# A change to a kernel

A Trainium2 kernel in raw Bass. Each change is traced through the code before it is run; then its result is given, and at the end why.

## The inputs

From the reference program:

~~~python
D_MODEL = 1024
BATCH = 1
SEQ = 256
DEPTH = 2
HEAD_DIM = 64
BLOCK = 128
LRU_WIDTH = D_MODEL // 2
LRU_BLOCKS = 8
LRU_BLOCK = LRU_WIDTH // LRU_BLOCKS
CONV_WIDTH = 4
LRU_C = 8.0
FOX_HEADS = (D_MODEL // 2) // HEAD_DIM
DIL_HEADS = (D_MODEL // 2) // HEAD_DIM
DIL_PATTERN = ((128, 1), (512, 4), (2048, 16))
SWA_Q_HEADS = (D_MODEL // 2) // HEAD_DIM
SWA_KV_HEADS = 2
SWA_WINDOW = 128
MEM_LEN = 256
XA_HEADS = 4
XA_HEAD_DIM = D_MODEL // XA_HEADS
D_FF = 4 * D_MODEL
ROPE_THETA = 10000.0
EPS = 1e-6
N_EVEN = (DEPTH + 1) // 2
N_ODD = DEPTH // 2
FOX_W = FOX_HEADS * HEAD_DIM
DIL_W = DIL_HEADS * HEAD_DIM
SWA_QW = SWA_Q_HEADS * HEAD_DIM
SWA_KW = SWA_KV_HEADS * HEAD_DIM
AB_IN = 2 * LRU_WIDTH + 3 * FOX_W + FOX_HEADS
AB_MIX = LRU_WIDTH + FOX_W
CD_IN = 3 * DIL_W + SWA_QW + 2 * SWA_KW
CD_MIX = DIL_W + SWA_QW
DEPTH_2 = 1
GRID_W = 64
N_Q_HEADS = 8
N_KV_HEADS = 2
ATTN_WIDTH = N_Q_HEADS * HEAD_DIM
KV_WIDTH = N_KV_HEADS * HEAD_DIM
Q_BLOCK = 128
DN_HEADS = 8
def setup_inputs(seed=0):
    out = dict(first_inputs(seed))
    for name, value in second_inputs(seed + 1).items():
        if name != "x":
            out[name + "_2"] = value
    return out
def setup_inputs(seed=0):
    import zlib
    import numpy as np
    out = dict(_drawn_inputs(seed))
    spreads = {}
    factors = {'lru_b_a': 8.0,
     'lru_b_i': 3.425,
     'cd_sink': 8.0,
     'xa_norm': 3.073,
     'b_ada_2': 5.005,
     'norm1_w_2': 3.358,
     'q_norm_w_2': 8.0,
     'k_norm_w_2': 8.0,
     'dn_norm_w_2': 7.719,
     'norm2_w_2': 3.332}
    for name, (base, spread) in spreads.items():
        noise = np.random.default_rng([zlib.crc32(name.encode()), seed]).standard_normal(out[name].shape)
        drawn = base * np.exp(spread * noise) if base else spread * noise
        out[name] = __import__('jax').numpy.asarray(drawn.astype(out[name].dtype))
    for name, factor in factors.items():
        out[name] = (out[name] * factor).astype(out[name].dtype)
    return out
~~~

## The kernel

This version passes the check below. Parts that the changes do not touch are left out, as marked.

~~~python
import math
from contextlib import ExitStack
import numpy as np
import concourse.bass as bass
from concourse import mybir
F32 = mybir.dt.float32
ALU = mybir.AluOpType
ACT = mybir.ActivationFunctionType
AX = mybir.AxisListType
P = 128
S = 256
D = 1024
DC = D // P
TT = S // P
# ... lines 15 to 17 left out
NE = 16
CAP = 2 * S // NE
EG = P // CAP
NG = NE // EG
# ... lines 22 to 26 left out
COLS = {}
# ... lines 28 to 36 left out
CONS = {}
NCON = 0
for _name, _n in (("ones", P), ("eps", 1), ("ident", P), ("rot2", P),
# ... lines 40 to 44 left out
def constants():
    c = np.zeros((P, NCON), np.float32)
    def put(name, a):
        at, n = CONS[name]
        a = np.asarray(a, np.float32).reshape(a.shape[0], -1)
        c[:a.shape[0], at:at + n] = a
    i = np.arange(P)
    put("ident", np.eye(P))
    put("ones", np.ones((P, P)))
# ... lines 54 to 87 left out
    put("slot", np.broadcast_to(np.arange(CAP), (P, CAP)))
# ... lines 89 to 133 left out
def program(nc, a, out, plan):
    ctx = ExitStack()
    with ctx:
        def sb(name, n):
            return ctx.enter_context(nc.sbuf_tensor(name, [P, n], F32))
        def sem(name):
            return ctx.enter_context(nc.semaphore(name))
        ring = sb("ring", SLOTS * UNIT)
        xTt, hTt, side = sb("xT", DC * S), sb("hT", DC * S), sb("side", 2080)
        cols, cons, small_w = sb("cols", NCOL), sb("cons", NCON), sb("small_w", 64 + 256 + 128)
        arena, lru_w_, rtp = sb("arena", 13104), sb("lru_w", 1024), sb("root_pairs", 1024)
        more, rt, rs, sml = sb("more", 1280), sb("root", S), sb("rstd", S), sb("sml", 760)
        pb = ctx.enter_context(nc.psum_tensor("pb", [P, 8, 512], F32))
        def view(t, at, *shape):
            v = t[:, at:at + math.prod(shape)]
# ... lines 149 to 153 left out
        def col(name, i=0, n=1):
            at = COLS[name][0] + i
            return cols[:, at:at + n]
        def con(name, *shape):
            return view(cons, CONS[name][0], *(shape or (CONS[name][1],)))
        ident, ones, eps = con("ident"), con("ones"), con("eps")
# ... lines 160 to 162 left out
        w_f, w_ba, w_rt = view(small_w, 0, DC, 8), view(small_w, 64, DC, 32), view(small_w, 320, DC, NE)
        xT, hT, memT = view(xTt, 0, DC, S), view(hTt, 0, DC, S), view(side, 0, DC, S)
# ... lines 165 to 202 left out
        rw = [more[0:NE, S * i:S * (i + 1)] for i in range(4)]
# ... lines 204 to 213 left out
        nmx, den, es, mxr = small(2, 2), small(2, 2), small(2, 2), small(2, 2)
        csil, modc, g1s, g2s, wq8, hgt1 = small(8), small(48), small(8), small(8), small(1), small(8)
        beta, gl, gct, ekd = small(2, NE), small(2, NE), small(2, NE), small(2, NE)
        sp_a = [small(2, NE) for _ in range(4)]
        alog = small(NE)
        betaF, betaS = small(2, 4, 2), small(2, 4, 2)
        aff, selc, raff = small(2, NE), small(2, NE), small(2)
        top8, warm, eps2, gg, spare = small(8), small(1), small(1), small(8), small(4)
# ... lines 222 to 237 left out
        def slot_ap(u):
# ... lines 239 to 241 left out
            t, at = slot_at(slot_of[u])
            if u >= NDENSE:
                return [t[:, at + i * UNIT // 2:at + (i + 1) * UNIT // 2] for i in range(2)]
            return t[:, at:at + (nr // P) * ncol].rearrange("p (c n) -> p c n", n=ncol)
        ESLOT = [ASLOT, TSLOT, SLOTS, R1, SLOTS + 1, LSLOT, R0, GSLOT, SPLIT]
        for e in range(NE):
            for j in range(NU):
                units.append((a["w_experts"][NU * e + j], D, 512))
                slot_of.append(ESLOT[(NU * e + j) % len(ESLOT)])
        nth = [slot_of[:u + 1].count(slot_of[u]) for u in range(len(units))]
        sga, sgd = view(ring, GSLOT * UNIT, DC, S), view(ring, GSLOT * UNIT + DC * S, DC, S)
        loaded = [sem(f"slot_loaded{i}") for i in range(SLOTS + 3)]
        filled = [sem(f"bank_filled{i}") for i in range(8)]
        freed = [sem(f"bank_freed{i}") for i in range(8)]
        small_w_in, filler_ready = sem("small_weights_loaded"), sem("filler_rows")
# ... lines 257 to 262 stand in the diff
        sum_ready, raw_ready = sem("squares_summed"), sem("raw_rows")
        mn_ready = sem("mem_normed")
        pads, uc_ready, gin_ready, gth_ready = sem("pads_zeroed"), sem("u_convolved"), sem("gelu_inner"), sem("gelu_tanh")
        hb_ready, ly_ready, la_ready = sem("half_biases"), sem("lru_exponent"), sem("lru_decay")
        lw_ready, lx_ready, lru_out = sem("lru_ratio"), sem("lru_root"), sem("lru_out")
        sp_abs, sp_exp, f_ready = sem("softplus_abs"), sem("softplus_exp"), sem("forget_cumulated")
        rot_ready = sem("rotated")
        mx_ready, p_ready, pn_ready, pt_ready = sem("row_max"), sem("probs_raw"), sem("probs_scaled"), sem("probs_turned")
        hid_ready = sem("mlp_squared")
        c_tanh, c_ready, ada_ready = sem("c_tanh"), sem("c_silu"), sem("modulation_rows_summed")
        cin_ready, cv_ready, cvt_ready, cvs_ready = sem("conv_in"), sem("convolved"), sem("conv_tanh"), sem("conv_silu")
        l2_sq, l2_ready = sem("head_squares"), sem("head_normed")
        ba_th, g_ready, gc_ready, gx_ready = sem("beta_tanh"), sem("log_decay"), sem("cumulated"), sem("decay_rate")
        dd_ready, dec_ready, er_ready = sem("decay_diff"), sem("decay_exp"), sem("decay_row_exp")
        kg_ready, kd_ready, ekd_ready, ekx_ready = sem("decayed_kq"), sem("decayed_k_rows"), sem("tile_decay"), sem("tile_exp")
        dn_ready, dzt_ready = sem("delta_gated"), sem("dz_tanh")
        mg_ready = sem("merged")
        rt_mx, rt_e, aff_ready = sem("router_max"), sem("router_exp"), sem("affinity")
        sel_ready, P_ready, PG_ready = sem("selection"), sem("one_hot"), sem("one_hot_gated")
        eth_ready, eg_ready, hg_ready = sem("expert_tanh"), sem("expert_gate"), sem("expert_hidden")
        fin_out = sem("result_chunks")
        dve_step, act_step = sem("dve_step"), sem("act_step")
        blocks_out, blocks_in, inv_out = sem("blocks_stored"), sem("blocks_loaded"), sem("inverses_stored")
        tc_in, tt_in, t64_in = sem("small_inverses_loaded"), sem("diagonals_loaded"), sem("wide_inverses_loaded")
        one_ready, tt_zero, t64_zero, solved = sem("identity"), sem("diagonals_zeroed"), sem("wide_zeroed"), sem("solved")
        inv_ready, s_zero = sem("head_roots_inverted"), sem("states_zeroed")
# ... lines 289 to 308 left out
        def wide_sum(k):
            return wsum[2][:, k, :] if k < 3 else rs[:, :]
        NORMS = ("ab", "mem", "xa0", "mlp0", "cd", "xa1", "mlp1", "final", "n1", "n2")
        SUMMED = ("mem", "xa0", "mlp0", "cd", "xa1", "mlp1", "final")
        FOLDED = ("mlp0", "cd", "mlp1")
        def raw(k):
            return (lru_w_, rtp)[k // 4][:, S * (k % 4):S * (k % 4) + S]
# ... lines 316 to 321 left out
        def copied(eng, *names):
            for name in names:
                b, _, use = fillings[name]
                eng.wait_ge(freed[b], use)
# ... lines 326 to 335 left out
        def _(pe):
            at, bank, hs = [0], [0], [0]
            def fill(name, b=None):
                if b is None:
                    b = bank[0]
                    bank[0] = (b + 1) % 4
                if taken[b]:
                    pe.wait_ge(freed[b], taken[b])
                taken[b] += 1
                fillings[name] = (b, None, taken[b])
                return pb[:, b, :]
            def mark(ins, name, complete=True, u=None):
                b, _, use = fillings[name]
                marks[b] += 1
                ins.then_inc(filled[b], 1)
                if complete:
                    fillings[name] = (b, marks[b], use)
                if u is not None:
                    unit_read[u] = (b, marks[b])
            def take():
                while at[0] in ada_units:
                    at[0] += 1
                u = at[0]
                at[0] += 1
                pe.wait_ge(loaded[slot_of[u]], landed(u))
                return slot_ap(u), u
            def mm(o, l, r, st, sp):
                return nc.tensor.matmul(o, l, r, start=st, stop=sp)
# ... lines 364 to 367 left out
            def columns(tag, rhs, kc=DC, ready=None, middle=None, banks=(None, None), order=None):
                w, u = take()
                nt = w.shape[2] // P
                for b in range(0, nt, 2):
                    ps = fill(f"{tag}{b // 2}", banks[b // 2])
                    for j in range(2):
                        for i, k in enumerate(order or range(kc)):
                            if ready is not None and b == 0 and j == 0:
                                ready(i)
# ... lines 377 to 381 left out
            def raw_columns(tag, norm_tag):
                base = 8 * FOLDED.index(norm_tag)
                columns(tag, raw, ready=lambda i: pe.wait_ge(raw_ready, base + i + 1), middle=norm_tag,
                        order=FINISHED if norm_tag == "cd" else None)
            def norm_of_sum(tag, squares_=sq, b=None):
                ps = fill(f"norm_{tag}", b)
                pe.wait_ge(sum_ready, SUMMED.index(tag) + 1)
                mark(mm(ps[:, 0:S], ones, squares_[:, 0, :], True, True), f"norm_{tag}")
            def rows(tag, lhs, w, u, c0, n):
                for t in range(TT):
# ... lines 392 to 395 left out
                    mark(last, f"{tag}{t}", u=u if t == TT - 1 else None)
            def twice(tag, w):
                for g in range(2):
                    ps = fill(f"{tag}{g}")
                    for k in range(DC):
                        last = mm(ps[:, 0:S], w[:, k, g * P:(g + 1) * P], hT[:, k, :], k == 0, k == DC - 1)
                    mark(last, f"{tag}{g}")
            def norm(tag, sq=sq):
                ps = fill(f"norm_{tag}")
                for c in range(DC):
                    pe.wait_ge(norm_sq, 8 * NORMS.index(tag) + c + 1)
                    last = mm(ps[:, 0:S], ones, sq[:, c, :], c == 0, c == DC - 1)
                mark(last, f"norm_{tag}")
            gate_unit = [None, None]
            def gates(n, part, parts, b=None):
# ... lines 411 to 415 left out
                for m in range(2 * DC * part // parts, 2 * DC * (part + 1) // parts):
                    j, k = divmod(m, DC)
                    c = 2 * (n % 2) + j
                    last = mm(ps[:, j * S:(j + 1) * S], w[:, k, c * P:(c + 1) * P], hT[:, k, :], k == 0, k == DC - 1)
# ... lines 420 to 455 left out
            def paired(items, ready, between):
                def scores(item):
                    stage, p = item
                    if p == 0:
                        ready[stage]()
                    ps = [fill(f"s{first(item) + e}", 4 + e) for e in range(2)]
                    last = [None, None]
                    for qb in range(2):
# ... lines 464 to 468 left out
                        if stage == "fox":
                            for e in range(2):
                                at_ = HD * e + 2 * p + e
                                pick = ident[half(e), at_:at_ + 1].broadcast_to([HD, P])
# ... lines 473 to 509 left out
            def attention(stage, ready, between=None):
# ... lines 511 to 618 left out
            ready = chunk_wait(h_ready)
# ... lines 620 to 647 left out
            def cross(layer):
                columns(f"xk{layer}_0_", raw, ready=lambda k: pe.wait_ge(mn_ready, 9 * layer + k + 1), banks=(5, 6))
# ... lines 650 to 677 left out
                ready = chunk_wait(h_ready)
# ... lines 679 to 696 left out
            def mlp(layer):
                raw_columns(f"up{layer}_0_", f"mlp{layer}")
                ready = chunk_wait(h_ready)
# ... lines 700 to 704 left out
                for i in range(8):
# ... lines 706 to 735 left out
                    if i in (5, 7):
                        for f in (2, 3, 0, 1):
                            ps = fill(f"dn{layer}_{i // 4 - (i == 5)}_{f}", f)
                            for t in range(TT):
# ... lines 740 to 744 left out
            ready = chunk_wait(h_ready)
            def turned(*rs):
                for r in rs:
# ... lines 748 to 752 left out
            columns("cd_kc", hT, ready=ready)
            turned(0, 1)
            w, u = take()
            rows("cd_vc", hT, w, u, 0, 512)
            turned(2, 3)
            columns("cd_qd", hT)
# ... lines 759 to 761 left out
            rows("cd_vd", hT, w, u, 2 * P, P)
# ... lines 763 to 777 left out
            mm(sums[0][:, 0:S], ones, sq[:, 0, :], True, False)
            mm(sums[1][:, 0:S], ones, raw(0), True, False)
            mm(sums[1][:, 0:S], epsm, sq[:, 0, :], False, False)
            pe.wait_ge(norm_sq, 8 * NORMS.index("final") + 16)
            mm(sums[1][:, 0:S], ones, raw(FINISHED[7]), False, False)
            mark(mm(sums[1][:, 0:S], epsm, sq[:, FINISHED[7], :], False, True), "norm_n1")
            mark(mm(sums[0][:, 0:S], ones, sq[:, FINISHED[7], :], False, True), "norm_final")
            ready = chunk_wait(h_ready)
            ps = fill("ba")
            for t in range(TT):
                for k in range(DC):
                    if t == 0:
                        ready(k)
                    last = mm(ps[:, 32 * t:32 * t + 32], hT[:, k, t * P:(t + 1) * P], w_ba[:, k, :], k == 0, k == DC - 1)
            mark(last, "ba")
            columns("dk", hT)
            columns("dq", hT)
            columns("aq", hT)
            pe.wait_ge(g_ready, 1)
            ps = fill("gc")
            for t in range(TT):
                for d in range(2):
                    mm(ps[:, 16 * t + 8 * d:16 * t + 8 * d + 8], cum[:, d, :], gl[:, t, 8 * d:8 * d + 8], True, True)
                last = mm(ps[:, 32 + 16 * t:48 + 16 * t], ones, gl[:, t, :], True, True)
# ... lines 802 to 808 left out
            def head_spread(tag, order, inverse, count, b=None):
                pe.wait_ge(inv_ready, count)
                for r in order:
                    ps = fill(f"{tag}{r}", None if b is None else b + r)
                    for j in range(2):
                        c = 2 * (2 * r + j)
                        for i in range(2):
                            last = mm(ps[half(i), j * S:(j + 1) * S], ident[0:16, c + i:c + i + 1].broadcast_to([16, HD]),
# ... lines 817 to 822 left out
            head_spread("l2", (2, 3, 0, 1), rs[0:16, :], 1)
            rows("av", hT, w, u, 2 * P, P)
            def triangle(h):
                r, c = half(h), h // 2
                ps = fill(f"kk{h}", 4 + 2 * (h % 2))
                for t in range(TT):
# ... lines 829 to 833 left out
                for d in range(2):
                    for t in range(TT):
                        j = 2 * d + t
                        last = mm(ps[:, j * P:(j + 1) * P],
                                  gl[:, t, 8 * d + h:8 * d + h + 1].broadcast_to([P, P]), cum[:, d, :], True, True)
                mark(last, f"gr{h}")
            copied(pe, *(f"l2{r}" for r in range(4)))
            for i, tag in enumerate(("dv", "dz")):
                w, u = take()
                for c in range(4):
# ... lines 844 to 847 left out
                    for k in range(DC):
                        last = mm(ps[:, j * S:(j + 1) * S], w[:, k, c * P:(c + 1) * P], hT[:, k, :], k == 0, k == DC - 1)
# ... lines 850 to 865 left out
            for i in range(2):
                for t in range(TT):
# ... lines 868 to 872 left out
            def one(b, rows_, at, n, l, r):
                return mm(pb[rows_, b, at:at + n], l, r, True, True)
# ... lines 875 to 929 left out
            copied(pe, *(f"tok{i}{t}" for i in range(2) for t in range(TT)))
# ... lines 931 to 958 left out
            for b in range(2):
                ps = [fill(f"do{e}{b}", (0, 6)[e] + b) for e in range(2)]
                for c in (2 * b, 2 * b + 1):
                    for t in range(TT):
# ... lines 963 to 974 left out
            for b in range(4):
                ps = fill(f"au{b}")
                for j in range(2):
                    for k in range(4):
                        last = mm(ps[:, j * S:(j + 1) * S], w[:, k, (2 * b + j) * P:(2 * b + j + 1) * P], gaT[:, k, :], k == 0, k == 3)
                mark(last, f"au{b}", u=u if b == 3 else None)
                if b == 0:
# ... lines 982 to 987 stand in the diff
                ps = fill(f"du{b}")
                for j in range(2):
                    for k in range(4):
                        last = mm(ps[:, j * S:(j + 1) * S], w[:, k, (2 * b + j) * P:(2 * b + j + 1) * P], dnT[:, k, :], k == 0, k == 3)
                mark(last, f"du{b}", u=u if b == 3 else None)
            columns("wo0_", sga, ready=lambda k: pe.wait_ge(mg_ready, k // 2 + 1))
            columns("wo1_", sga)
            norm("n2")
# ... lines 996 to 1006 stand in the diff
                    for c in range(4):
                        last = nc.tensor.transpose(ps[:, c * P:(c + 1) * P], hT[:, 4 * i + c, t * P:(t + 1) * P], ident)
                    mark(last, f"h2_{t}{i}")
            pe.wait_ge(aff_ready, 1)
            ps = fill("affT")
            for t in range(TT):
                last = nc.tensor.transpose(ps[0:NE, t * P:(t + 1) * P], aff[:, t, :], ident)
# ... lines 1014 to 1019 left out
            for t in range(TT):
                last = nc.tensor.transpose(ps[:, 16 * t:16 * t + 16], rw[2][:, t * P:(t + 1) * P], ident[0:NE, 0:NE])
# ... lines 1022 to 1024 left out
            def gather(g, i, b=None):
                ps = fill(f"xe{g}{i}", b)
                for c in range(4):
                    for t in range(TT):
# ... lines 1029 to 1035 left out
            for e in range(NE):
                gate_up(e)
                turn_gates(e)
                if e % EG < 2 and e < NE - EG:
# ... lines 1040 to 1043 left out
        def full(eng, name):
            b, m, _ = fillings[name]
            eng.wait_ge(filled[b], m)
            return pb[:, b, :], freed[b]
# ... lines 1048 to 1052 left out
        def _(sp):
# ... lines 1054 to 1077 left out
            sp.dma_start(xT, a["xT"].rearrange("(c p) t -> p c t", p=P)).then_inc(x_in, 16)
            sp.wait_ge(x_in, 16)
            for u in range(len(units)):
# ... lines 1081 to 1093 left out
                if u == NDENSE + ESLOT.index(SPLIT):
                    full(sp, "norm_n2")
# ... lines 1096 to 1104 left out
                t, at = slot_at(slot_of[u])
                n = nr // P * ncol
                sp.dma_start(t[:, at:at + n], w[:, 0:n]).then_inc(loaded[slot_of[u]], 16)
# ... lines 1108 to 1111 left out
            for c in range(4):
                sp.wait_ge(fin_out, c + 1)
                sp.dma_start(out.rearrange("(c p) t -> p c t", p=P)[:, 2 * c:2 * c + 2, :],
                             xT[:, 2 * c:2 * c + 2, :]).then_inc(out_sent, 16)
            sp.wait_ge(out_sent, 64)
        @block.gpsimd
        def _(pool):
# ... lines 1119 to 1122 left out
            for c in range(DC):
                nc.gpsimd.tensor_scalar(raw(c), memT[:, c, :], col("mem_norm1", c), None, ALU.mult).then_inc(mn_ready, 1)
# ... lines 1125 to 1151 left out
            for d in range(2):
                ins = nc.gpsimd.tensor_tensor(d_kd[:, d, :, :], ktok[:, d, :].rearrange("p (h x) -> p h x", h=8),
                                              ekd[:, d, 8 * d:8 * d + 8].unsqueeze(2).broadcast_to([P, 8, HD]), ALU.mult)
# ... lines 1155 to 1158 left out
        def _(act):
            def fn(o, i, f, **kw):
                return nc.scalar.activation(o, i, f, **kw)
# ... lines 1162 to 1175 left out
                    fn(dst[:, c, :], src[:, c, :], ACT.Square).then_inc(norm_sq, 1)
            def pair_squares(tag):
                for i in range(4):
                    copied(act, f"{tag}{i // 2}_{i % 2}")
                    fn(sq[:, 2 * i:2 * i + 2, :], xT[:, 2 * i:2 * i + 2, :], ACT.Square).then_inc(norm_sq, 2)
            def root(tag):
                ps, free = full(act, f"norm_{tag}")
                fn(rt[:, :], ps[:, 0:S], ACT.Sqrt, scale=1.0 / D, bias=eps).then_inc(free, 1)
# ... lines 1184 to 1191 stand in the diff
            def residual(tag):
                return [f"{tag}{c // 4}_{c % 4 // 2}" for c in range(DC)]
            pcount = [0]
            def gates(n):
                ps, free = full(act, f"sg{n // 2}_{n % 2}")
                dst = (sga, sgd)[n // 4]
                fn(dst[:, 2 * (n % 4):2 * (n % 4) + 2, :], pairs(ps), ACT.Tanh, scale=0.5).then_inc(free, 1)
            def paired(items, out_of, more_=None):
                def exps(item):
                    stage, p = item
                    for e in range(2):
                        n = first(item) + e
                        act.wait_ge(mx_ready, n + 1)
                        for qb in range(2):
                            row = pr2[:, n % 4, qb, 0:P if qb == 0 else S]
                            ins = fn(row, row, ACT.Exp, bias=nmx[:, e, qb:qb + 1], accum_out=den[:, e, qb:qb + 1])
                        if stage == "swa":
                            ins = fn(es[:, e, :], nmx[:, e, :], ACT.Exp, bias=col("sink", 2 * p + e))
# ... lines 1210 to 1222 left out
            def attention(stage, out_of):
                h0, heads, wide = FIRST_HEAD[stage], HEADS[stage], stage in WIDE
                def exps(h):
# ... lines 1226 to 1229 left out
                    for qb in range(2):
                        ins = fn(pr[:, e, qb, :], pairs(ps)[:, qb, :], ACT.Exp, bias=nmx[:, e, qb:qb + 1],
                                 accum_out=den[:, e, qb:qb + 1])
# ... lines 1233 to 1250 left out
            squares(xT)
# ... lines 1252 to 1254 left out
            fn(sp_t[1], sp_t[0], ACT.Exp, scale=-1.0).then_inc(sp_exp, 1)
# ... lines 1256 to 1260 left out
            fn(fz[1], fz[0], ACT.Exp, scale=-1.0).then_inc(sp_exp, 1)
# ... lines 1262 to 1264 left out
            for c in range(4):
                ps, free = full(act, f"lr{c}")
                fn(l_r[:, c, :], ps[:, 0:S], ACT.Tanh, scale=0.5, bias=hba[:, c:c + 1])
                fn(l_i[:, c, :], ps[:, S:2 * S], ACT.Tanh, scale=0.5, bias=hbi[:, c:c + 1]).then_inc(free, 1)
# ... lines 1269 to 1272 left out
            fn(l_a, l_r, ACT.Exp, scale=-1.0)
# ... lines 1274 to 1277 left out
            fn(warm, eps, ACT.Exp)
            for i in range(2):
                copy(f"ab_k{i}", kT[:, 2 * i:2 * i + 2, :], pairs)
            for t in range(TT):
                copy(f"ab_v{t}", vt[:, t, 0:512])
            def mem_squares(i):
                if i in (1, 2):
                    act.wait_ge(mem_in, 16)
                    c = 4 * i - 4
                    fn(hT[:, c:c + 4, :], memT[:, c:c + 4, :], ACT.Square).then_inc(norm_sq, 4)
# ... lines 1288 to 1304 left out
            def mlp(layer):
# ... lines 1306 to 1310 left out
                for i in range(2):
# ... lines 1312 to 1317 left out
                    for c in FINISHED[4 * i:4 * i + 4]:
                        copied(act, f"dn{layer}_{c // 4}_{c % 4}")
                        if layer == 0:
                            fn(sq[:, c, :], xT[:, c, :], ACT.Square).then_inc(norm_sq, 1)
                        else:
                            fn(sq[:, c, :], xT[:, c, :], ACT.Square)
                            fn(raw(c), xT[:, c, :], ACT.Square, scale=col("final_norm", c)).then_inc(norm_sq, 2)
# ... lines 1325 to 1329 left out
            for t in range(TT):
# ... lines 1331 to 1335 left out
            for t in range(TT):
# ... lines 1337 to 1341 left out
            fn(rt[:, :], ps[:, 0:S], ACT.Sqrt, scale=1.0 / D, bias=eps2).then_inc(free, 1)
            ps, free = full(act, "norm_final")
            fn(raw(1), ps[:, 0:S], ACT.Sqrt, scale=1.0 / D, bias=eps).then_inc(free, 1)
            shift(0)
            def head_squares(dst, src_):
                fn(dst, src_, ACT.Square).then_inc(l2_sq, 1)
            def head_root(tag, dst, scale):
                ps, free = full(act, f"{tag}_sum")
                fn(dst, ps[0:16, 0:S], ACT.Sqrt, scale=scale, bias=eps[0:16, :]).then_inc(free, 1)
# ... lines 1351 to 1354 left out
            fn(beta, ps[:, 0:64].rearrange("p (t n) -> p t n", t=2)[:, :, 0:NE], ACT.Tanh, scale=0.5).then_inc(ba_th, 1)
# ... lines 1356 to 1359 left out
            fn(sp_a[1], sp_a[0], ACT.Exp, scale=-1.0).then_inc(sp_exp, 1)
            fn(alog, col("a_log", 0, NE), ACT.Exp).then_inc(sp_exp, 1)
# ... lines 1362 to 1376 left out
            head_root("l2", rt[0:16, :], 0.25)
# ... lines 1378 to 1382 left out
            fn(ekd, ekd, ACT.Exp).then_inc(ekx_ready, 1)
            for t in range(TT):
                copy(f"av{t}", gv[:, t, :], lambda ps: ps[:, 0:P])
            for h in range(8):
# ... lines 1387 to 1390 left out
                fn(two, two, ACT.Exp).then_inc(dec_ready, 1)
                for d in range(2):
                    ins = fn(d_qg[r, 2 * c + d, :], fours(ps)[r, 2 * d + second(d), :], ACT.Exp)
# ... lines 1394 to 1406 left out
            for t in range(TT):
                copy(f"tok0{t}", ktok[:, t, :])
            for t in range(TT):
# ... lines 1410 to 1426 left out
            for e in range(2):
                copy(f"st{e}", d_S[half(e), e, :, :], lambda ps: ps[half(e), :].rearrange("p (n x) -> p n x", n=8))
            for b in range(2):
                for e in range(2):
                    copy(f"do{e}{b}", d_o[half(e), 2 * b:2 * b + 2, :], lambda ps: pairs(ps[half(e), :]))
            for r in range(2):
                copied(act, f"do0{r}", f"do1{r}")
                head_squares(osq[:, 2 * r:2 * r + 2, :], d_o[:, 2 * r:2 * r + 2, :])
# ... lines 1435 to 1448 stand in the diff
            copy("xe00", xe[:, 0, 0:4, :], fours)
            for e in range(NE):
                ps, _ = full(act, f"gu{e}")
                fn(tg[:, e % 2, :], ps[:, 0:S], ACT.Tanh, scale=0.5).then_inc(eth_ready, 1)
                copy(f"pg{e}", PGq[:, e % 2, :], lambda ps: ps[:, 0:S])
                if e % EG < 2 and e < NE - EG:
                    g, i = 1 + e // EG, e % EG
                    copy(f"xe{g}{i}", xe[:, g % 2, 4 * i:4 * i + 4, :], fours)
# ... lines 1457 to 1459 left out
        def _(dve):
# ... lines 1461 to 1466 left out
            def invert(tag):
                copied(dve, f"norm_{tag}")
                link(V.reciprocal(rs[:, :], rt[:, :]))
            def by_rstd(n):
                return rs[:, :].unsqueeze(1).broadcast_to([P, n, S])
            def norm(tag, gain, dst=None, signal=None):
                invert(tag)
                for c in range(DC):
                    V.scalar_tensor_tensor((hT if dst is None else dst)[:, c, :], xT[:, c, :], gain(c), rs[:, :],
                                           ALU.mult, ALU.mult).then_inc(h_ready if signal is None else signal, 1)
            def shifted_norm(tag, gain):
                invert(tag)
                for c in range(DC):
                    V.scalar_tensor_tensor(hT[:, c, :], xT[:, c, :], gain[:, c:c + 1], rs[:, :], ALU.mult, ALU.mult
                                           ).then_inc(hs_ready, 1)
            def add(tag, gain=None):
                for i in range(4):
                    name = f"{tag}{i // 2}_{i % 2}"
                    ps, free = full(dve, name)
                    V.tensor_tensor(xT[:, 2 * i:2 * i + 2, :], xT[:, 2 * i:2 * i + 2, :], pairs(ps), ALU.add).then_inc(free, 1)
                    if gain is not None:
                        copied(dve, name)
                        for c in (2 * i, 2 * i + 1):
                            V.tensor_scalar(raw(c), xT[:, c, :], gain(c), None, ALU.mult).then_inc(raw_ready, 1)
# ... lines 1491 to 1496 left out
            def log1p(t, e_count, res, z):
                dve.wait_ge(sp_exp, e_count)
                link(V.tensor_scalar(t[0], t[1], 2.0, None, ALU.add))
                link(V.reciprocal(t[0], t[0]))
# ... lines 1501 to 1508 left out
            def paired(items, more_=None):
                for item in items:
                    stage, p = item
                    for e in range(2):
                        n = first(item) + e
                        ps, free = full(dve, f"s{n}")
                        for qb in range(2):
                            nk = P if qb == 0 else S
                            start = col("sink", 2 * p + e) if stage == "swa" else NEG
                            ins = V.tensor_tensor_reduce(
                                out=pr2[:, n % 4, qb, 0:nk], in0=ps[:, qb * S:qb * S + nk],
                                in1=con(CAUSAL[stage], 2, S)[:, qb, 0:nk],
                                scale=1.0, scalar=start, op0=ALU.add, op1=ALU.max, accum_out=mxr[:, e, qb:qb + 1])
                        ins.then_inc(free, 1)
                        copied(dve, f"s{n}")
                        V.tensor_scalar(nmx[:, e, :], mxr[:, e, :], -1.0, None, ALU.mult).then_inc(mx_ready, 1)
                    for e in range(2):
# ... lines 1526 to 1530 left out
                        link(V.reciprocal(den[:, e, :], den[:, e, :]))
# ... lines 1532 to 1537 left out
            def attention(stage, between=None):
                h0, heads = FIRST_HEAD[stage], HEADS[stage]
                def row_max(h):
                    n = h0 + h
                    ps, free = full(dve, f"s{n}")
                    V.tensor_reduce(nmx[:, n % 2, :], pairs(ps), AX.X, ALU.max, negate=True).then_inc(mx_ready, 1)
                def scale(h):
# ... lines 1545 to 1547 left out
                    link(V.reciprocal(den[:, e, :], den[:, e, :]))
# ... lines 1549 to 1604 left out
            link(V.reciprocal(l_i, l_i))
# ... lines 1606 to 1614 left out
            def sum_memory():
                dve.wait_ge(norm_sq, 8 * NORMS.index("mem") + 8)
                link(V.tensor_tensor(hT[:, 0:4, :], hT[:, 0:4, :], hT[:, 4:8, :], ALU.add))
                link(V.tensor_tensor(hT[:, 0:2, :], hT[:, 0:2, :], hT[:, 2:4, :], ALU.add))
                V.tensor_tensor(hT[:, 0, :], hT[:, 0, :], hT[:, 1, :], ALU.add).then_inc(sum_ready, 1)
            paired(FOX, sum_memory)
            invert("mem")
            for c in range(DC):
                V.scalar_tensor_tensor(raw(c), memT[:, c, :], col("mem_norm0", c), rs[:, :], ALU.mult, ALU.mult).then_inc(mn_ready, 1)
# ... lines 1624 to 1669 left out
            def collect_values(layer, i):
                banks = [fillings[f"pv{layer}_{i}_{j}"][0] for j in range(4)]
                p = [pb[:, b, :] for b in banks]
                c11, c12, c21, c22 = (vt[:, t, 512 * i + S * f:512 * i + S * (f + 1)] for t in range(TT) for f in range(2))
# ... lines 1674 to 1701 left out
            def modulated(i):
                ps, free = full(dve, f"ada{i}")
                V.tensor_tensor(modc[:, 4 * i:4 * i + 4], ps[:, 0:4], col("b_ada", 4 * i, 4), ALU.add).then_inc(free, 1)
            def mlp(layer, gain=None):
# ... lines 1706 to 1735 left out
                for at, c in enumerate(FINISHED):
# ... lines 1737 to 1741 left out
                    V.tensor_tensor(xT[:, c, :], xT[:, c, :], ps[:, 0:S], ALU.add).then_inc(free, 1)
                    if gain is not None:
                        copied(dve, name)
                        V.tensor_scalar(raw(c), xT[:, c, :], gain(c), None, ALU.mult).then_inc(raw_ready, 1)
                        if at > 1:
                            add_square(at - 1)
                    elif at > 1:
                        add_both(at - 1)
# ... lines 1750 to 1801 left out
            def add_both(at):
                c = FINISHED[at]
                dve.wait_ge(norm_sq, 8 * NORMS.index("final") + 2 * at + 2)
                for first_, other in ((sq[:, 0, :], sq[:, c, :]), (raw(0), raw(c))):
                    ins = V.tensor_tensor(first_, first_, other, ALU.add)
                    if at < DC - 2:
                        link(ins)
                if at == DC - 2:
                    ins.then_inc(sum_ready, 1)
            def add_square(at):
                c = FINISHED[at]
                dve.wait_ge(norm_sq, 8 * NORMS.index("cd") + at + 1)
                ins = V.tensor_tensor(sq[:, 0, :], sq[:, 0, :], sq[:, c, :], ALU.add)
                if at < DC - 1:
# ... lines 1816 to 1818 left out
            def rotate(name, z, dst, cs, sn, ta, tb):
                ps, free = full(dve, name)
                both = lambda t: con(t).unsqueeze(1).broadcast_to([P, 2, S])
# ... lines 1822 to 1843 left out
            link(V.reciprocal(rs[:, :], rt[:, :]))
            for c in range(DC):
                V.scalar_tensor_tensor(hT[:, c, :], xT[:, c, :], gg[:, c:c + 1], rs[:, :], ALU.mult, ALU.mult).then_inc(hs_ready, 1)
# ... lines 1847 to 1849 left out
            dve.wait_ge(hs_ready, 8)
            link(V.reciprocal(rs[:, :], raw(1)))
            for c in range(DC):
                V.scalar_tensor_tensor(xT[:, c, :], xT[:, c, :], col("final_norm", c), rs[:, :], ALU.mult, ALU.mult)
# ... lines 1854 to 1866 left out
            def head_inverse(tag, dst, src_):
                copied(dve, f"{tag}_sum")
                V.reciprocal(dst, src_).then_inc(inv_ready, 1)
            ps, free = full(dve, "ba")
            dve.wait_ge(ba_th, 1)
            for t in range(TT):
                ins = V.tensor_tensor(sp_a[3][:, t, :], ps[:, 32 * t + 16:32 * t + 32], col("dt_bias", 0, NE), ALU.add)
# ... lines 1874 to 1884 left out
            for t in range(TT):
                ins = V.scalar_tensor_tensor(gl[:, t, :], sp_a[1][:, t, :], -1.0, alog, ALU.mult, ALU.mult)
# ... lines 1887 to 1896 left out
            head_inverse("l2", rs[0:16, :], rt[0:16, :])
# ... lines 1898 to 1908 left out
            def triangle(h):
# ... lines 1910 to 1912 left out
                kq = ps[:, 2 * P:4 * P].rearrange("p (t c) -> p t c", t=2).unsqueeze(1).broadcast_to([P, 2, 2, P])
# ... lines 1914 to 1944 left out
            def substitute(j):
                n, w = NB - 1 - j, j + 1
                tmp = s_tmp[:, 0:n * w].rearrange("p (a b) -> p a b", a=n)
                link(V.tensor_tensor(tmp, lower[:, j + 1:NB, j:j + 1].broadcast_to([P, n, w]),
                                     result[:, j:j + 1, 0:w].broadcast_to([P, n, w]), ALU.mult))
# ... lines 1950 to 1982 left out
            def by_beta(v, e):
                return v[:, e, :, :].rearrange("p c d -> p (c d)").unsqueeze(2).broadcast_to([P, 8, HD])
# ... lines 1985 to 1997 left out
            V.scalar_tensor_tensor(g2s, modc[:, 32:40], 1.0, col("norm2", 0, 8), ALU.add, ALU.mult)
            link(V.tensor_scalar(hgt1, modc[:, 16:24], 0.5, None, ALU.mult))
            head_inverse("on", rs[0:16, :], rt[0:16, :])
# ... lines 2001 to 2007 left out
            for tag, dst in (("au", sga), ("du", sgd)):
                for b in range(4):
                    ps, free = full(dve, f"{tag}{b}")
                    z = dst[:, 2 * b:2 * b + 2, :]
                    n = b + (0 if tag == "au" else 4)
                    copied(dve, f"sg{n // 2}_{n % 2}")
                    V.scalar_tensor_tensor(z, z, 1.0, pairs(ps), ALU.add, ALU.mult).then_inc(free, 1)
# ... lines 2015 to 2020 stand in the diff
                    c = 2 * i + j
# ... lines 2022 to 2032 stand in the diff
            ins.then_inc(aff_ready, 1)
            ps, free = full(dve, "affT")
            V.tensor_copy(rw[0], ps[0:NE, 0:S]).then_inc(free, 1)
            copied(dve, "affT")
            for r in range(CAP // 8):
                now = rw[0] if r == 0 else rw[1]
                link(V.max(top8[0:NE, :], now))
                link(V.match_replace(rw[1], top8[0:NE, :], now, -1.0))
# ... lines 2041 to 2045 left out
            V.tensor_copy(selc, ps[:, 0:32].rearrange("p (t n) -> p t n", t=2)).then_inc(free, 1)
            copied(dve, "selT")
            def by_slot(v):
                return v.unsqueeze(2).broadcast_to([P, NE, CAP])
            for t in range(TT):
                ins = V.tensor_tensor(Ph[:, t, :].rearrange("p (e r) -> p e r", e=NE),
                                      con("slot").unsqueeze(1).broadcast_to([P, NE, CAP]), by_slot(selc[:, t, :]), ALU.is_equal)
            ins.then_inc(P_ready, 1)
            dve.wait_ge(P_ready, 1)
            def gated(e):
                if e > 1:
                    full(dve, f"pg{e - 2}")
                V.tensor_tensor(Pq[:, e % 2, :].rearrange("p (t q r) -> p t q r", t=TT, q=4),
                                Ph[:, :, e * CAP:(e + 1) * CAP].unsqueeze(2).broadcast_to([P, TT, 4, CAP]),
                                aff[:, :, e:e + 1].unsqueeze(3).broadcast_to([P, TT, 4, CAP]), ALU.mult).then_inc(PG_ready, 1)
# ... lines 2061 to 2064 left out
            for e in range(NE):
# ... lines 2066 to 2073 left out
                if e + 2 < NE:
                    gated(e + 2)
            for i in range(4):
                ps, _ = full(dve, f"sum{i}")
                for j in range(2):
                    c = 2 * i + j
                    ins = V.scalar_tensor_tensor(xT[:, c, :], ps[:, j * S:(j + 1) * S], modc[:, 40 + c:41 + c], xT[:, c, :],
                                                 ALU.mult, ALU.add)
                ins.then_inc(fin_out, 1)
def kernel(**inputs):
# ... lines 2084 to 2088 left out
    def spread(v):
        return np.broadcast_to(v.reshape(1, -1), (P, v.size))
# ... lines 2091 to 2113 left out
    arrays = {
        "xT": np.ascontiguousarray(a["x"][0].T), "memT": np.ascontiguousarray(a["mem"][0].T),
# ... lines 2116 to 2122 left out
    up = np.stack([a["w_gate_2"][0], a["w_up_2"][0]], axis=1).reshape(NE, 2, 4, 2, P, 4, S)
    arrays["w_experts"] = np.concatenate([
        up.transpose(0, 2, 4, 3, 5, 1, 6).reshape(NE, 4, P, UNIT),
        a["w_down_2"][0].reshape(NE, 2, 4, P, D).transpose(0, 1, 3, 2, 4).reshape(NE, 2, P, UNIT)],
        axis=1).reshape(NE * 6, P, UNIT)
# ... lines 2128 to 2145 left out
~~~

## The check

Each version is built for the chip and then run in the instruction-level simulator with its race detector on. The run must end, and the outputs must be finite and agree with the reference within bounds. A version can fail by a data race, a semaphore race, a deadlock, NaN or inf, wrong values, a read of memory that it has not written, or a refusal by the build. The simulator fills memory that was never written with NaN and refuses most reads of bytes that still belong to an earlier tile. The race detector takes semaphore waits and drains, with what follows from them, as order. Queue order serves between TensorE's matmuls and transposes, except in the row-tile case below; on another engine it does not order a compute instruction's write after an earlier compute instruction's read, whatever the distance. It also counts as data races, when nothing orders them, two engines on one PSUM bank and 32-partition quadrant, reads included; two matmuls from different row tiles of one tiling mode into one bank and quadrant; and two Pool instructions in which different Q7 cores both read or both write the same 16 partitions, the cores being counted from each operand's start partition. A wait on an engine's compute instruction covers its earlier compute instructions. Most reads of SBUF or PSUM bytes last written under another tensor's name are refused, padding included.

## Change 1, to the kernel above

~~~diff
--- before.py
+++ after.py
@@ -257,6 +257,7 @@
         small_in, late_in, lru_w_in = sem("small_loaded"), sem("constants_loaded"), sem("lru_w_loaded")
         x_in, mem_in, out_sent = sem("x_loaded"), sem("mem_loaded"), sem("out_sent")
         hs_ready = sem("h_scaled")
+        z_ready, r_inverted, rt_exp = sem("router_rows"), sem("router_factor"), sem("router_powers")
         vw_ready, vh_ready, vp_ready, v_ready = sem("value_weights_summed"), sem("memory_summed"), sem("value_copied"), sem("values")
         ws_ready, q_copied, q_ready = sem("weights_and_rows_summed"), sem("first_product_copied"), sem("quarters")
         norm_sq, h_ready = sem("norm_squares"), sem("h_ready")
@@ -982,6 +983,10 @@
                     head_sums("on", [(c, osq[:, c, :], 8 + c // 2) for c in range(4)], 5)
                 if b == 1:
                     head_spread("on", range(2), rs[0:16, :], 3, 5)
+            ps = fill("shift_logits", 4)
+            for k in range(DC):
+                last = mm(ps[:, 0:NE], modc[:, 24 + k:25 + k].broadcast_to([P, P]), w_rt[:, k, :], k == 0, k == DC - 1)
+            mark(last, "shift_logits")
             pe.wait_ge(dn_ready, 2)
             w, u = take()
             for b in range(4):
@@ -996,11 +1001,18 @@
             ready = chunk_wait(h_ready)
             ps = fill("router")
             for k in range(DC):
-                ready(k)
+                pe.wait_ge(z_ready, k + 1)
                 for t in range(TT):
-                    last = nc.tensor.matmul(ps[:, 16 * t:16 * t + 16], hT[:, k, t * P:(t + 1) * P], w_rt[:, k, :],
+                    last = nc.tensor.matmul(ps[:, 16 * t:16 * t + 16], raw(k)[:, t * P:(t + 1) * P], w_rt[:, k, :],
                                             start=k == 0 and t == 0, stop=k == DC - 1, skip_group_check=True)
             mark(last, "router")
+            pe.wait_ge(r_inverted, 1)
+            ps = fill("factor")
+            for t in range(TT):
+                last = mm(ps[:, t:t + 1], rs[0:1, t * P:(t + 1) * P], ones[0:1, 0:1], True, True)
+            mark(last, "factor")
+            for k in range(DC):
+                ready(k)
             for t in range(TT):
                 for i in range(2):
                     ps = fill(f"h2_{t}{i}")
@@ -1184,8 +1196,8 @@
                 if tag in ("xa0", "cd", "xa1"):
                     fn(warm, eps, ACT.Exp)
             shifted = [0]
-            def shift(at):
-                for c in range(DC):
+            def shift(at, first_=0, end_=DC):
+                for c in range(first_, end_):
                     shifted[0] += 1
                     act.wait_ge(hs_ready, shifted[0])
                     fn(hT[:, c, :], hT[:, c, :], ACT.Identity, bias=modc[:, at + c:at + c + 1]).then_inc(h_ready, 1)
@@ -1435,14 +1447,13 @@
             head_root("on", rt[0:16, :], 1.0 / HD)
             squares(xT, residual("wo"))
             root("n2")
-            shift(24)
             fn(warm, eps, ACT.Exp)
+            shift(24, 0, 4)
             act.wait_ge(rt_mx, 1)
-            ps, free = full(act, "router")
             for t in range(TT):
-                ins = fn(aff[:, t, :], ps[:, NE * t:NE * t + NE], ACT.Exp, bias=nmx[:, 0, t:t + 1],
-                         accum_out=raff[:, t:t + 1])
-            ins.then_inc(free, 1)
+                ins = fn(aff[:, t, :], selc[:, t, :], ACT.Exp, bias=nmx[:, 0, t:t + 1], accum_out=raff[:, t:t + 1])
+            ins.then_inc(rt_exp, 1)
+            shift(24, 4, 8)
             for t in range(TT):
                 for i in range(2):
                     copy(f"h2_{t}{i}", h2t[t][:, 512 * i:512 * (i + 1)])
@@ -2015,6 +2026,9 @@
                     if tag == "du":
                         copied(dve, f"du{b}", f"au{b}")
                         V.tensor_tensor(sga[:, 2 * b:2 * b + 2, :], sga[:, 2 * b:2 * b + 2, :], z, ALU.add).then_inc(mg_ready, 1)
+            ps, free = full(dve, "shift_logits")
+            V.tensor_copy(alog, ps[:, 0:NE]).then_inc(free, 1)
+            copied(dve, "shift_logits")
             for i in range(4):
                 ps, free = full(dve, f"wo{i // 2}_{i % 2}")
                 for j in range(2):
@@ -2022,11 +2036,28 @@
                     ins = V.scalar_tensor_tensor(xT[:, c, :], ps[:, j * S:(j + 1) * S], hgt1[:, c:c + 1], xT[:, c, :],
                                                  ALU.mult, ALU.add)
                 ins.then_inc(free, 1)
-            shifted_norm("n2", g2s)
-            ps, _ = full(dve, "router")
-            V.tensor_reduce(nmx[:, 0, :], ps[:, 0:32].rearrange("p (t n) -> p t n", t=2), AX.X, ALU.max,
-                            negate=True).then_inc(rt_mx, 1)
+                copied(dve, f"wo{i // 2}_{i % 2}")
+                for c in (2 * i, 2 * i + 1):
+                    V.tensor_scalar(raw(c), xT[:, c, :], g2s[:, c:c + 1], None, ALU.mult).then_inc(z_ready, 1)
+            copied(dve, "norm_n2")
+            V.reciprocal(rs[:, :], rt[:, :]).then_inc(r_inverted, 1)
+            dve.wait_ge(r_inverted, 1)
+            dve.wait_ge(z_ready, DC)
+            def normed(first_, end_):
+                for c in range(first_, end_):
+                    V.tensor_tensor(hT[:, c, :], raw(c), rs[:, :], ALU.mult).then_inc(hs_ready, 1)
+            normed(0, 4)
+            ps, free = full(dve, "factor")
+            V.tensor_copy(gg[:, 0:2], ps[:, 0:2]).then_inc(free, 1)
+            copied(dve, "factor")
+            ps, free = full(dve, "router")
+            for t in range(TT):
+                ins = V.scalar_tensor_tensor(selc[:, t, :], ps[:, NE * t:NE * t + NE], gg[:, t:t + 1], alog, ALU.mult, ALU.add)
+            ins.then_inc(free, 1)
             copied(dve, "router")
+            V.tensor_reduce(nmx[:, 0, :], selc, AX.X, ALU.max, negate=True).then_inc(rt_mx, 1)
+            normed(4, 8)
+            dve.wait_ge(rt_exp, 1)
             link(V.reciprocal(raff, raff))
             for t in range(TT):
                 ins = V.tensor_scalar(aff[:, t, :], aff[:, t, :], raff[:, t:t + 1], None, ALU.mult)
~~~

### Trace

1. Hunks in order:
 - Three semaphores are added: `z_ready`, `r_inverted`, `rt_exp`.
 - PE gains `shift_logits` in bank 4: eight matmuls of broadcast `modc[:, 24+k]` with `w_rt`.
 - PE's router reads `raw(k)` under `z_ready`; a `factor` fill transposes row 0 of `rs`; the `h_ready` waits move after it.
 - ACT's `shift` takes a range.
 - ACT runs chunks 0-3, then the exps from `selc` with `rt_exp`, then chunks 4-7; its free of the router bank goes.
 - DVE copies the shift logits to `alog`.
 - DVE writes `raw(c)`, `rs`, `hT` in two halves, `gg[:, 0:2]`, `selc` and `nmx`, and frees `factor` and `router`.

2. Arithmetic. The former logits were sum((x·g2s·rstd + shift)·w). The new raw product is sum(x·g2s·w) per token, scaled by rstd of that token, plus sum(shift·w). In `shift_logits` the stationary operand has the same column in all 128 places, so each output partition holds the same 16 sums over p and k. In `factor`, K=1, M=128, N=1 gives `ps[m, t] = rs[0, t*128+m]·1`. `rs` holds the same value in every partition, because the norm matmul uses all-ones weights. `selc = ps*gg[:, t] + alog` is therefore the logit. The max is negated as before and goes in as the bias of the exp. The values agree up to rounding.

3. Who orders `modc[:, 24:32]` before the PE read? DVE writes it in `modulated`. DVE also issues `V.scalar_tensor_tensor(g2s, modc[:, 32:40], ...)` before `head_inverse("on", ...)`, so the modulation columns are in place by then if chunks go in rising order. PE waits `inv_ready` at 3 in `head_spread("on", ..., 3, 5)` when b == 1, ahead of the new fill. A wait on that DVE instruction covers its earlier ones. `w_rt` sits in `small_w` beside `w_ba`; the old router read had no closer printed wait either, and the load lines are left out.

4. Bank 4. Could the fill meet a live occupant? `fill` waits `freed[4]` at `taken[4]`, and `mark` and the DVE `then_inc(free, 1)` give one fill and one free. The following PE work is `du`, `wo` and `norm("n2")`, on banks 0-3 as printed. DVE reaches the copy after the `du` loop, which needs no fill later than the `du` fills. No cycle shows.

5. `alog` reuse. ACT wrote it under `sp_exp`; DVE read it for `gl`. DVE queue order does not order the new write after that read. The `gl` result goes through `g_ready` to PE, which then fills `gc`, and much later PE fills such as `au0` are awaited by DVE. PE's wait on `g_ready` precedes those fills, so the read is ordered. `copied(dve, "shift_logits")` closes the read of `alog` later.

6. `raw(c)`. The eight chunks are 256 columns each, four in `lru_w_` and four in `rtp`, filling both 1024-column tensors. DVE has waited `wo0_0` full before the first write, hence all PE reads in `du` and earlier are finished, as are readers PE waited for. `copied(dve, f"wo...")` orders the xT updates before the multiplies. `z_ready` reaches 2, 4, 6, 8 over i = 0..3. PE at k=0 waits 1, at k=3 waits 4, at k=7 waits 8; that matches. `raw(c)` is written under the same names that are read.

7. Does an expert load fall on `raw` while it is live? SP waits `full(sp, "norm_n2")` for the SPLIT slot, which is before the router finishes. A unit is D·512/128 = 4096 columns, its halves 2048; `lru_w_` and `rtp` hold 1024 each, so neither tensor can hold such a half. The address lines of that slot are left out; the sizes speak against an overlap.

8. `rs`. `copied(dve, "norm_n2")` waits for ACT's Sqrt into `rt`. The previous `rs[0:16]` was read by PE in the spread, before `au` and `du` fills that DVE awaited. PE waits `r_inverted` 1 before `factor`; DVE waits it too before `normed`, and waits `z_ready` 8 for `raw`. Both start flags in `factor` clear bits, not data, as the Trainium skill's PSUM page says, so column 0 survives the second matmul.

9. Rotation of banks 0-3. Let `wo0_0` be at x. Then `wo` takes x..x+3, `norm_n2` x, `router` x+1, `factor` x+2, `h2_00` x+3, `h2_01` x, `h2_10` x+1, `h2_11` x+2, `affT` x+3. `h2_01` needs ACT's root free, `h2_10` DVE's router free, `h2_11` the factor free, and `affT` ACT's copy of `h2_00`. All precede any wait on those fills. Later default fills move by one bank, still guarded by `freed`; the expert fills are partly left out.

10. Deadlock round trip. DVE: `normed(0, 4)`, wait factor, wait router, max, `normed(4, 8)`, wait `rt_exp`. PE: router needs `z_ready` 8, factor needs `r_inverted` 1; both precede DVE's waits. ACT: `shift(24, 0, 4)` needs four more `hs_ready` (9..12), then `rt_mx`, exps, `rt_exp`, then 13..16. DVE gives the second four before it waits `rt_exp`. PE's eight `ready(k)` waits come after `factor`. No cycle.

11. `gg` and `selc`. The earlier readers of `gg` incremented `hs_ready`, and `dve.wait_ge(hs_ready, 8)` covered them. `copied(dve, "factor")` orders the new `gg` before use. `copied(dve, "router")` orders `selc` before the reduce. ACT reads `selc` after `rt_mx`; DVE later overwrites `selc` with slots after `rt_exp` 1, which covers both exps. The reduce's own read is ordered by `rt_mx` to ACT to `rt_exp`. `aff` and `raff` are also ready by `rt_exp`.

12. Later reuse of `raw` memory. DVE's reads in `normed` pass through `hs_ready`, ACT, `h_ready` for all eight chunks, and PE before any `h2` transpose. So ACT's h2 copies and DVE's work after `affT` both come after the reads. PE's router reads precede those fills as well.

13. Legality. The new DVE operations take at most one PSUM tensor input each, and pointer scalars do not count. ACT reads SBUF. No Pool or DMA access to PSUM is added. ACT's `Identity` next to `Exp` is safe for the tables, since the skill's ScalarE page puts cheap functions in every set.

14. Weighing. No fault was found. The riskiest new access is PE's read of `raw(k)` in the reused `lru_w_` and `rtp`, closed by `pe.wait_ge(z_ready, k + 1)` and by the `wo` fills ahead of the writes. What remains open is the unprinted slot addresses and expert bank choices, plus rounding at the top-k border. The forecast is a pass.

Verdict before the run: it passes the check (chance of passing: 80 in 100).

### Result

The version passed the check.

## Why change 1 passed

A near version deadlocked:

~~~text
DeadlockException: Deadlock detected!
simulate(): machine quiescent with 49 timeline(s) still parked — deadlock:
  core 0 I-4313: parked on SemWait { wait: SyncWait { sync_type: semaphore, id: 118, ant_name: Some("bank_freed1"), wait_mode: sem_ge_imm, wait_value: Some(50), wait_reg: None }, receive_overhead_ns: 29 }
  core 0 I-6259: parked on SemWait { wait: SyncWait { sync_type: semaphore, id: 110, ant_name: Some("bank_filled1"), wait_mode: sem_ge_imm, wait_value: Some(67), wait_reg: None }, receive_overhead_ns: 0 }
[cut]
~~~

From that version to this one:

~~~diff
--- before.py
+++ after.py
@@ -984,5 +984,5 @@
                 if b == 1:
                     head_spread("on", range(2), rs[0:16, :], 3, 5)
-            ps = fill("shift_logits")
+            ps = fill("shift_logits", 4)
             for k in range(DC):
                 last = mm(ps[:, 0:NE], modc[:, 24 + k:25 + k].broadcast_to([P, P]), w_rt[:, k, :], k == 0, k == DC - 1)
~~~

The riskiest point is the bank of `shift_logits`. PE issues it before the four `du` fills, but DVE frees it only after the whole `for tag, dst in (("au", sga), ("du", sgd))` loop.

Default fills rotate with `bank[0] = (b + 1) % 4`. In the near version `shift_logits` took some bank x of 0 to 3. Then `du0`, `du1` and `du2` took the other three, and `du3` came back to x. There `fill` executes `pe.wait_ge(freed[b], taken[b])`, which needs DVE's copy of `shift_logits`. DVE could not reach that copy, because it waited for `du3` to be full.

The message fits: I-4313 waits for `bank_freed1` at 50 and I-6259 for `bank_filled1` at 67, both on bank 1. They are likely PE before `du3` and SP waiting for it, with DVE's own wait in the part cut; the message does not name the engines.

`ps = fill("shift_logits", 4)` takes the bank outside the rotation and leaves the cursor alone, so no `du` fill needs the late free. The deciding rule comes from the code: a fill must not need a bank whose free follows, on the consumer's queue, a wait for that same fill. The passing run bears this out in the simulator.

On a chip. No chip run of this version is shown, and a pass in the simulator leaves that open.

The trace in hindsight. Step 4 decided it: DVE's copy comes after the `du` loop, and `du` uses banks 0-3 while the new fill has bank 4. It did not say that the explicit 4 is what prevents a cycle, and step 14 ranked `raw(k)` as the riskiest access instead.

Step 8 is loose where it puts the spread "before `au` and `du` fills": that holds only from `au2` on. The spread stands in the `b == 1` branch, after `au0` and `au1`; the ordering holds through the later fills.

Step 3 guessed the chunk order of `modc` and left the load of `w_rt` open. Step 5 rests on the left-out increment of `g_ready`, step 7 on left-out slot addresses. The pass settles these, and the top-k rounding, for this check only.

To carry over. When a fill is added to a rotating bank pool, count the fills issued before its consumer frees it. If a later fill reuses its bank and the consumer waits for that fill first, the kernel deadlocks; here a bank outside the rotation for the new fill prevents that.
